# A change to a kernel

A Trainium2 kernel in Tile for eight cores. Each change is traced through the code before it is run; then its result is given, and at the end why.

## The reference

~~~python
import jax, jax.numpy as jnp
from jax import lax
import numpy as np
D_MODEL = 1024
BATCH = 1
SEQ = 512
DEPTH = 2
PLE_DIM = 256
N_MIXERS = 2
N_FOX_LAYERS = (DEPTH + 1) // 2
N_DIL_LAYERS = DEPTH // 2
FOX_HEADS = 16
FOX_HEAD_DIM = D_MODEL // FOX_HEADS
FOX_WIDTH = FOX_HEADS * FOX_HEAD_DIM
FOX_IN = 4 * FOX_WIDTH + FOX_HEADS
QUERY_BLOCK = 128
FORGET_BIAS_CENTER = 2.0
DIL_PATTERN = ((128, 1), (512, 4), (2048, 16))
DIL_GROUPS = len(DIL_PATTERN)
DIL_HEADS_PER_GROUP = 8
DIL_HEAD_DIM = D_MODEL // DIL_HEADS_PER_GROUP
DIL_HEADS = DIL_GROUPS * DIL_HEADS_PER_GROUP
DIL_QKV = DIL_HEADS * DIL_HEAD_DIM
DIL_WIDTH = DIL_HEADS_PER_GROUP * DIL_HEAD_DIM
DIL_IN = 3 * DIL_QKV + DIL_WIDTH
ALIBI_MAX_EXP = 8.0
RMS_EPS = 1e-6
kernel_name = "fox_dilated_hybrid_trunk"
def rms_norm(x, g):
    xf = x.astype(jnp.float32)
    y = xf * lax.rsqrt(jnp.mean(xf * xf, axis=-1, keepdims=True) + RMS_EPS)
    return (y * g.astype(jnp.float32)).astype(x.dtype)
def alibi_slopes(n):
    return 2.0 ** (-ALIBI_MAX_EXP * jnp.arange(1, n + 1, dtype=jnp.float32) / n)
def fox_mixer(h, w_in, b_f, w_out):
    B, S, _ = h.shape
    proj = h @ w_in
    q = proj[..., :FOX_WIDTH].reshape(B, S, FOX_HEADS, FOX_HEAD_DIM)
    k = proj[..., FOX_WIDTH:2 * FOX_WIDTH].reshape(B, S, FOX_HEADS, FOX_HEAD_DIM)
    v = proj[..., 2 * FOX_WIDTH:3 * FOX_WIDTH].reshape(B, S, FOX_HEADS, FOX_HEAD_DIM)
    z = proj[..., 3 * FOX_WIDTH:4 * FOX_WIDTH]
    f_logit = proj[..., 4 * FOX_WIDTH:]
    log_f = jax.nn.log_sigmoid((f_logit + b_f).astype(jnp.float32))
    c = jnp.cumsum(log_f, axis=1)
    nb = S // QUERY_BLOCK
    qb = q.reshape(B, nb, QUERY_BLOCK, FOX_HEADS, FOX_HEAD_DIM).transpose(1, 0, 2, 3, 4)
    cqb = c.reshape(B, nb, QUERY_BLOCK, FOX_HEADS).transpose(1, 0, 3, 2)
    qpos = jnp.arange(S).reshape(nb, QUERY_BLOCK)
    kpos = jnp.arange(S)
    ck = c.transpose(0, 2, 1)
    scale = FOX_HEAD_DIM ** -0.5
    def block(args):
        qi, ci, pi = args
        s = jnp.einsum('bqhd,bkhd->bhqk', qi, k).astype(jnp.float32) * scale
        s = s + ci[..., None] - ck[:, :, None, :]
        s = jnp.where((kpos[None, :] <= pi[:, None])[None, None], s, -jnp.inf)
        pr = jax.nn.softmax(s, axis=-1)
        return jnp.einsum('bhqk,bkhd->bqhd', pr.astype(v.dtype), v)
    o = lax.map(block, (qb, cqb, qpos))
    o = o.transpose(1, 0, 2, 3, 4).reshape(B, S, FOX_WIDTH)
    return (o * jax.nn.silu(z)) @ w_out
def dilated_window_attention(q, k, v, slopes, window, dilation):
    B, S, Hg, hd = q.shape
    L = S // dilation
    nW = window // dilation
    nb = -(-L // nW)
    Lp = nb * nW
    Bd = B * dilation
    def to_blocks(t):
        t = t.reshape(B, L, dilation, Hg, hd).transpose(0, 2, 1, 3, 4).reshape(Bd, L, Hg, hd)
        t = jnp.pad(t, ((0, 0), (0, Lp - L), (0, 0), (0, 0)))
        return t.reshape(Bd, nb, nW, Hg, hd)
    def with_prev(t):
        prev = jnp.pad(t, ((0, 0), (1, 0), (0, 0), (0, 0), (0, 0)))[:, :-1]
        return jnp.concatenate([prev, t], axis=2)
    qb = to_blocks(q)
    kk = with_prev(to_blocks(k))
    vv = with_prev(to_blocks(v))
    i = jnp.arange(nW)[:, None]
    j = jnp.arange(2 * nW)[None, :]
    dist = nW + i - j
    key_pos = (jnp.arange(nb)[:, None, None] - 1) * nW + j[None]
    valid = (dist >= 0)[None] & (dist <= nW)[None] & (key_pos >= 0)
    bias = -slopes.astype(jnp.float32)[:, None, None] * (dist * dilation).astype(jnp.float32)
    scale = hd ** -0.5
    s = jnp.einsum('znqhd,znkhd->znhqk', qb, kk).astype(jnp.float32) * scale + bias[None, None]
    s = jnp.where(valid[None, :, None], s, -jnp.inf)
    lse = jax.nn.logsumexp(s, axis=-1, keepdims=True)
    pr = jnp.exp(s - lse)
    o = jnp.einsum('znhqk,znkhd->znqhd', pr.astype(v.dtype), vv)
    o = o.reshape(Bd, Lp, Hg, hd)[:, :L]
    o = o.reshape(B, dilation, L, Hg, hd).transpose(0, 2, 1, 3, 4).reshape(B, S, Hg, hd)
    lse = lse[..., 0].transpose(0, 1, 3, 2).reshape(Bd, Lp, Hg)[:, :L]
    lse = lse.reshape(B, dilation, L, Hg).transpose(0, 2, 1, 3).reshape(B, S, Hg)
    return o, lse
def dilated_mixer(h, w_in, w_out):
    B, S, _ = h.shape
    proj = h @ w_in
    shp = (B, S, DIL_GROUPS, DIL_HEADS_PER_GROUP, DIL_HEAD_DIM)
    q = proj[..., :DIL_QKV].reshape(shp)
    k = proj[..., DIL_QKV:2 * DIL_QKV].reshape(shp)
    v = proj[..., 2 * DIL_QKV:3 * DIL_QKV].reshape(shp)
    z = proj[..., 3 * DIL_QKV:]
    slopes = alibi_slopes(DIL_HEADS).reshape(DIL_GROUPS, DIL_HEADS_PER_GROUP)
    outs, lses = [], []
    for g, (window, dilation) in enumerate(DIL_PATTERN):
        o, l = dilated_window_attention(q[:, :, g], k[:, :, g], v[:, :, g], slopes[g], window, dilation)
        outs.append(o)
        lses.append(l)
    wts = jax.nn.softmax(jnp.stack(lses), axis=0)
    o = jnp.sum(wts[..., None] * jnp.stack(outs).astype(jnp.float32), axis=0)
    o = o.astype(h.dtype).reshape(B, S, DIL_WIDTH)
    return (o * jax.nn.silu(z)) @ w_out
def setup_float32(seed: int = 0) -> dict:
    key = jax.random.key(0)
    ks = jax.random.split(key, 14)
    f32 = jnp.float32
    nrm = lambda k, shape, fan_in: jax.random.normal(k, shape, f32) * fan_in ** -0.5
    return {
        "x": jax.random.normal(ks[0], (BATCH, SEQ, D_MODEL), f32),
        "p": jax.random.normal(ks[1], (DEPTH, BATCH, SEQ, PLE_DIM), f32),
        "fox_norm": 1.0 + 0.02 * jax.random.normal(ks[2], (N_FOX_LAYERS, D_MODEL), f32),
        "fox_w_in": nrm(ks[3], (N_FOX_LAYERS, D_MODEL, FOX_IN), D_MODEL),
        "fox_b_f": FORGET_BIAS_CENTER + 0.5 * jax.random.normal(ks[4], (N_FOX_LAYERS, FOX_HEADS), f32),
        "fox_w_out": nrm(ks[5], (N_FOX_LAYERS, FOX_WIDTH, D_MODEL), FOX_WIDTH),
        "dil_norm": 1.0 + 0.02 * jax.random.normal(ks[6], (N_DIL_LAYERS, D_MODEL), f32),
        "dil_w_in": nrm(ks[7], (N_DIL_LAYERS, D_MODEL, DIL_IN), D_MODEL),
        "dil_w_out": nrm(ks[8], (N_DIL_LAYERS, DIL_WIDTH, D_MODEL), DIL_WIDTH),
        "ple_w_up": nrm(ks[9], (DEPTH, PLE_DIM, D_MODEL), PLE_DIM),
        "ple_w_gate": nrm(ks[10], (DEPTH, D_MODEL, D_MODEL), D_MODEL),
        "final_norm": 1.0 + 0.02 * jax.random.normal(ks[11], (D_MODEL,), f32),
    }
def reference_float32(x, p, fox_norm, fox_w_in, fox_b_f, fox_w_out, dil_norm, dil_w_in, dil_w_out,
              ple_w_up, ple_w_gate, final_norm):
    h = x
    for i in range(DEPTH):
        j = i // N_MIXERS
        if i % N_MIXERS == 0:
            h = h + fox_mixer(rms_norm(h, fox_norm[j]), fox_w_in[j], fox_b_f[j], fox_w_out[j])
        else:
            h = h + dilated_mixer(rms_norm(h, dil_norm[j]), dil_w_in[j], dil_w_out[j])
        h = h + (p[i] @ ple_w_up[i]) * jax.nn.sigmoid(h @ ple_w_gate[i])
    return rms_norm(h, final_norm)
_drawn_inputs = setup_float32
def setup_float32(seed=0):
    import zlib
    import numpy as np
    out = dict(_drawn_inputs(seed))
    spreads = {}
    factors = {'fox_norm': 7.237, 'dil_norm': 8.0, 'final_norm': 2.831}
    for name, (base, spread) in spreads.items():
        noise = np.random.default_rng([zlib.crc32(name.encode()), seed]).standard_normal(out[name].shape)
        drawn = base * np.exp(spread * noise) if base else spread * noise
        out[name] = __import__('jax').numpy.asarray(drawn.astype(out[name].dtype))
    for name, factor in factors.items():
        out[name] = (out[name] * factor).astype(out[name].dtype)
    return out
def setup_inputs():
    return {k: jnp.asarray(v).astype(jnp.bfloat16) for k, v in setup_float32(0).items()}
def reference(**inputs):
    out = reference_float32(**{k: v.astype(jnp.float32) for k, v in inputs.items()})
    return jax.tree.map(lambda v: v.astype(jnp.bfloat16), out)
~~~

## The kernel

This version passes the check below.

~~~python
import numpy as np
import ml_dtypes
from concourse import mybir
import concourse.bass as bass
from concourse.libnrt import PhysicalAddress
from concourse.replica_groups import get_dma_mask_from_physical, logical_to_physical_core_id
BF = mybir.dt.bfloat16
HF = mybir.dt.float16
F32 = mybir.dt.float32
ACT = mybir.ActivationFunctionType
OP = mybir.AluOpType
ET = mybir.EngineType
GROUPS = [list(range(8))]
EPS = 1e-6
NEG = -1e30
def input_shard_spec():
    return {}
def _dil_bias():
    slopes = 2.0 ** (-8.0 * np.arange(1, 25, dtype=np.float64) / 24.0)
    i = np.arange(128)[:, None]
    j = np.arange(128)[None, :]
    tab = np.zeros((8, 128, 9, 128), np.float32)
    for c in range(8):
        for b in range(7):
            d = 4 * (i - j) + 3 - b
            tab[c, :, b] = np.where((d >= 0) & (d <= 128), -slopes[c] * d, NEG)
        d = 4 * (i - j)
        tab[c, :, 7] = np.where(d >= 0, -slopes[8 + c] * d, NEG)
        tab[c, :, 8] = np.where((d >= 0) & (d % 16 == 0), -slopes[16 + c] * d, NEG)
    return tab.reshape(8 * 128, 9 * 128)
def kernel(tc, ins, outs):
    nc = tc.nc
    out = outs[0]
    eye = np.eye(128, dtype=np.float32)
    tri = np.triu(np.ones((128, 128), np.float32))
    causal = np.where(tri.T > 0, 0.0, NEG)
    cst_b = nc.inline_tensor(np.concatenate([eye, causal, tri], axis=1).astype(ml_dtypes.bfloat16), name="cst_b")
    sel = np.zeros((6, 2, 128), np.float32)
    sel[0:3, 0] = 1.0
    sel[3:6, 1] = 1.0
    cst_s = nc.inline_tensor(sel.reshape(6, 256).astype(ml_dtypes.bfloat16), name="cst_s")
    dil_tab = nc.inline_tensor(_dil_bias(), name="dil_tab")
    def after(dma, gate):
        if gate is not None:
            tc.add_manual_dep(dma.ins, gate.ins.name, mybir.DependencyInfo(mybir.DependencyClass.Sync, mybir.DependencyReason.DATA), reason="keep the DMA queues free for the exchange")
        return dma
    with (
        tc.sbuf_pool(name="sb", bufs=1) as sb,
        tc.sbuf_pool(name="wk", bufs=2) as wk,
        tc.psum_pool(name="pp", bufs=8) as pp,
        tc.manual_schedule(engines={ET.SP, ET.PE, ET.Activation, ET.DVE, ET.Pool}),
    ):
        def bank(shape, dt, name):
            return pp.tile(shape, dt, name=name, tag="bank")
        x = sb.tile([128, 4, 1024], BF, name="x", tag="x")
        xsrc = ins["x"][0].rearrange("(t p) c -> t p c", p=128)
        cb = sb.tile([128, 384], BF, name="cb")
        gl = sb.tile([8, 128], BF, name="gl")
        nc.scalar.dma_start(out=x[:, 0, :], in_=xsrc[0])
        nc.scalar.dma_start(out=cb[:], in_=cst_b[:, :])
        identb, maskb = cb[:, 0:128], cb[:, 128:256]
        nc.scalar.dma_start(out=gl[:], in_=ins["fox_norm"][0].rearrange("(k p) -> k p", p=128))
        pid = nc.sync.partition_id()
        res, half = pid // 2, (pid % 2) * 64
        fsrc = ins["fox_w_in"][0, :, 0:4096].rearrange("(kt p) (s c) -> p kt s c", p=128, c=1024)
        fsrc2 = ins["fox_w_in"][0].rearrange("(kt p) c -> p kt c", p=128)
        wf = [sb.tile([128, 8, 128], BF, name=f"wf{s}") for s in range(4)]
        wff = sb.tile([128, 8, 2], BF, name="wff")
        def load_wf(s):
            nc.sync.dma_start(out=wf[s][:], in_=fsrc[:, :, s, bass.ds(pid * 128, 128)])
        selb = sb.tile([6, 2, 128], BF, name="selb")
        nc.scalar.dma_start(out=selb[:], in_=cst_s[:, :].rearrange("p (h c) -> p h c", h=2))
        load_wf(1)
        for t in range(1, 4):
            nc.sync.dma_start(out=x[:, t, :], in_=xsrc[t])
        nc.sync.dma_start(out=wff[:], in_=fsrc2[:, :, bass.ds(pid * 2 + 4096, 2)])
        bfb = sb.tile([128, 2], BF, name="bfb")
        nc.sync.dma_start(out=bfb[:], in_=ins["fox_b_f"][0:1, bass.ds(pid * 2, 2)].to_broadcast([128, 2]))
        load_wf(0)
        load_wf(2)
        load_wf(3)
        xs = sb.tile([64, 1024], BF, name="xs")
        psh = [sb.tile([64, 256], BF, name=f"psh{i}") for i in range(2)]
        wo, wg, wu = [], [], []
        def load_layer(i, w_out):
            nc.sync.dma_start(out=psh[i][:], in_=ins["p"][i, 0].rearrange("(i r) c -> i r c", r=4)[bass.ds(half, 64), bass.ds(res, 1), :])
            u = sb.tile([128, 2, 1024], BF, name=f"wu{i}", tag="wu")
            nc.sync.dma_start(out=u[:], in_=ins["ple_w_up"][i].rearrange("(kt p) c -> p kt c", p=128))
            a = sb.tile([128, 8, 1024], BF, name=f"wo{i}", tag="wo")
            asrc = w_out[0].rearrange("(kt p) c -> p kt c", p=128)
            g = sb.tile([128, 8, 1024], BF, name=f"wg{i}", tag="wg")
            gsrc = ins["ple_w_gate"][i].rearrange("(kt p) c -> p kt c", p=128)
            for d, s in ((a, asrc), (g, gsrc)):
                for q in range(4):
                    nc.sync.dma_start(out=d[:, 2 * q:2 * q + 2, :], in_=s[:, 2 * q:2 * q + 2, :])
            wo.append(a), wg.append(g), wu.append(u)
        nc.sync.dma_start(out=xs[:], in_=ins["x"][0].rearrange("(i r) c -> i r c", r=4)[bass.ds(half, 64), bass.ds(res, 1), :])
        load_layer(0, ins["fox_w_out"])
        gd = sb.tile([16, 128], BF, name="gd")
        nc.sync.dma_start(out=gd[0:8, :], in_=ins["dil_norm"][0].rearrange("(k p) -> k p", p=128))
        nc.sync.dma_start(out=gd[8:16, :], in_=ins["final_norm"][:].rearrange("(k p) -> k p", p=128))
        wd = sb.tile([128, 10, 8, 128], BF, name="wd")
        dsrc = ins["dil_w_in"][0].rearrange("(kt p) (s c) -> p kt s c", p=128, c=1024)
        def load_wd(s, gate):
            after(nc.sync.dma_start(out=wd[:, s], in_=dsrc[:, :, s, bass.ds(pid * 128, 128)]), gate)
        for s in (0, 3, 1, 4):
            load_wd(s, None)
        mhalf = sb.tile([128, 4], F32, name="mhalf")
        nc.gpsimd.memset(mhalf[:], -0.5)
        onesb = sb.tile([128, 512], BF, name="onesb")
        nc.vector.memset(onesb[:], 1.0)
        warm = sb.tile([128, 1], F32, name="warm")
        nc.scalar.activation(warm[:], mhalf[:, 0:1], ACT.Exp)
        onesf = sb.tile([128, 128], F32, name="onesf")
        nc.gpsimd.memset(onesf[:], 1.0)
        epsf = sb.tile([1, 128], F32, name="epsf")
        nc.gpsimd.memset(epsf[:], 1024 * EPS)
        v_sb = sb.tile([128, 4, 2, 65], HF, name="v_sb")
        nc.gpsimd.memset(v_sb[:, :, :, 64:65], 1.0)
        vd = sb.tile([128, 4, 3, 129], HF, name="vd")
        nc.gpsimd.memset(vd[:, :, :, 128:129], 2.0)
        identf = sb.tile([128, 128], F32, name="identf")
        nc.gpsimd.tensor_copy(identf[:], identb)
        identh = sb.tile([128, 128], HF, name="identh")
        nc.gpsimd.tensor_copy(identh[:], identb)
        def spin(n):
            scr = bank([128, 512], F32, "spin")
            for _ in range(n):
                nc.tensor.matmul(scr[:], lhsT=onesb[:, 0:128], rhs=onesb[:], start=True, stop=True, skip_group_check=True)
        spin(5)
        gp = bank([128, 8], BF, "gps")
        nc.tensor.transpose(gp[:], gl[:], identb[0:8, 0:8])
        gfox32 = sb.tile([128, 8], F32, name="gfox32")
        nc.vector.tensor_copy(gfox32[:], gp[:])
        gsc = sb.tile([128, 8], F32, name="gsc")
        gda = sb.tile([128, 8], F32, name="gda")
        ghi = sb.tile([128, 8], F32, name="ghi")
        glo = sb.tile([128, 8], F32, name="glo")
        nc.vector.tensor_scalar(gsc[:], gfox32[:], 2097153.0, None, OP.mult)
        nc.vector.tensor_tensor(gda[:], gsc[:], gfox32[:], OP.subtract)
        nc.vector.tensor_tensor(ghi[:], gsc[:], gda[:], OP.subtract)
        nc.vector.tensor_tensor(glo[:], gfox32[:], ghi[:], OP.subtract)
        whi = [sb.tile([128, 8, 128], HF, name=f"whi{s}", tag=f"hT{s}") for s in range(2)]
        wlo = [sb.tile([128, 8, 128], HF, name=f"wlo{s}", tag=f"hT{2+s}") for s in range(2)]
        def g_on_pool(dst, src, g, k0, k1):
            nc.gpsimd.tensor_tensor(dst[:, k0:k1], src[:, k0:k1], g[:, k0:k1].unsqueeze(2).to_broadcast([128, k1 - k0, 128]), OP.mult)
        ss = sb.tile([128, 5], F32, name="ss")
        rstd = sb.tile([128, 4], F32, name="rstd")
        msq = sb.tile([128, 4], F32, name="msq")
        hrstd = sb.tile([128, 4], F32, name="hrstd")
        xT = sb.tile([128, 8, 512], BF, name="xT", tag="xT")
        def xtrans(t, j0=0, j1=8):
            tp = bank([128, j1 - j0, 128], BF, "tp")
            for j in range(j0, j1):
                nc.tensor.transpose(tp[:, j - j0, :], x[:, t, 128 * j:128 * j + 128], identb)
            return tp
        kps = bank([128, 512], F32, "kps")
        def kmm(t):
            ts = slice(t * 128, (t + 1) * 128)
            for part in range(2):
                for kt in range(8):
                    nc.tensor.matmul(kps[:, ts], lhsT=(whi, wlo)[part][1][:, kt, :], rhs=xT[:, kt, ts],
                                     start=t == 0 and kt == 0 and part == 0, stop=kt == 7 and part == 1, skip_group_check=True)
        def junk():
            return wk.tile([128, 1024], BF, name="junk", tag="sm", bufs=4)
        tp0 = xtrans(0)
        nc.scalar.activation(junk()[:], x[:, 0, :], ACT.Square, accum_out=ss[:, 0:1])
        nc.vector.tensor_copy(xT[:, :, 0:128], tp0[:])
        spin(1)
        g_on_pool(wlo[1], wf[1], glo, 0, 8)
        for kt in range(8):
            nc.vector.tensor_scalar(whi[1][:, kt, :], wf[1][:, kt, :], ghi[:, kt:kt + 1], None, OP.mult)
        tp1 = xtrans(1)
        nc.scalar.activation(junk()[:], x[:, 1, :], ACT.Square, accum_out=ss[:, 1:2])
        nc.vector.tensor_copy(xT[:, :, 128:256], tp1[:])
        kmm(0)
        tp2 = xtrans(2)
        nc.scalar.activation(junk()[:], x[:, 2, :], ACT.Square, accum_out=ss[:, 2:3])
        nc.vector.tensor_copy(xT[:, :, 256:384], tp2[:])
        kmm(1)
        tp3 = [xtrans(3, 0, 4), xtrans(3, 4, 8)]
        nc.scalar.activation(junk()[:, 0:512], x[:, 3, 0:512], ACT.Square, accum_out=ss[:, 3:4])
        nc.vector.tensor_tensor_reduce(junk()[:, 0:512], x[:, 3, 512:1024], x[:, 3, 512:1024], 1.0, 0.0, OP.mult, OP.add, ss[:, 4:5])
        nc.scalar.copy(xT[:, 0:4, 384:512], tp3[0][:])
        nc.vector.tensor_copy(xT[:, 4:8, 384:512], tp3[1][:])
        nc.vector.tensor_tensor(ss[:, 3:4], ss[:, 3:4], ss[:, 4:5], OP.add)
        nc.vector.tensor_scalar(msq[:], ss[:, 0:4], 1.0 / 1024, EPS, OP.mult, OP.add)
        wfh = sb.tile([128, 8, 2], HF, name="wfh")
        nc.gpsimd.tensor_tensor(wfh[:], wff[:], gfox32[:].unsqueeze(2).to_broadcast([128, 8, 2]), OP.mult)
        nc.gpsimd.tensor_tensor(rstd[:], msq[:], mhalf[:], OP.pow)
        fps = bank([128, 4, 2], F32, "fps")
        kmm(2)
        for t in range(4):
            for kt in range(8):
                nc.tensor.matmul(fps[:, t, :], lhsT=xT[:, kt, t * 128:(t + 1) * 128], rhs=wfh[:, kt, :],
                                 start=t == 0 and kt == 0, stop=kt == 7, skip_group_check=True)
        kmm(3)
        for kt in range(8):
            nc.vector.tensor_scalar(whi[0][:, kt, :], wf[0][:, kt, :], ghi[:, kt:kt + 1], None, OP.mult)
        for kt in range(5):
            nc.scalar.activation(wlo[0][:, kt, :], wf[0][:, kt, :], ACT.Copy, scale=glo[:, kt:kt + 1])
        g_on_pool(wlo[0], wf[0], glo, 5, 8)
        wv = [sb.tile([128, 8, 128], HF, name=f"wvz{s}") for s in range(2)]
        for s in range(2):
            g_on_pool(wv[s], wf[2 + s], gfox32, 0, 8)
        y = sb.tile([128, 4, 2], F32, name="y")
        nc.vector.tensor_tensor(y[:], fps[:], rstd[:].unsqueeze(2).to_broadcast([128, 4, 2]), OP.mult)
        nc.vector.tensor_tensor(y[:], y[:], bfb[:].unsqueeze(1).to_broadcast([128, 4, 2]), OP.add)
        mn = sb.tile([128, 8], F32, name="mn")
        yf = y[:].rearrange("p t h -> p (t h)")
        nc.vector.scalar_tensor_tensor(mn[:], yf, -1.0, yf, OP.mult, OP.min)
        ee = sb.tile([128, 8], F32, name="ee")
        nc.scalar.activation(ee[:], mn[:], ACT.Exp)
        ll = sb.tile([128, 8], F32, name="ll")
        nc.scalar.activation(ll[:], ee[:], ACT.Ln, bias=1.0)
        nc.scalar.activation(warm[:], ll[:, 0:1], ACT.Exp, scale=-1.0)
        lf = sb.tile([128, 4, 2], F32, name="lf")
        l3 = sb.tile([128, 4, 2, 3], BF, name="l3")
        lr = sb.tile([128, 4, 2], F32, name="lr")
        cc_ = sb.tile([128, 4, 2], F32, name="cc_")
        qps = bank([128, 512], F32, "qps")
        def qmm(part, k0, k1):
            for kt in range(k0, k1):
                nc.tensor.matmul(qps[:], lhsT=(whi, wlo)[part][0][:, kt, :], rhs=xT[:, kt, :], start=kt == 0 and part == 0, stop=kt == 7 and part == 1)
        r3 = sb.tile([128, 4, 3], BF, name="r3")
        rr = sb.tile([128, 4], F32, name="rr")
        nc.vector.tensor_copy(r3[:, :, 0], rstd[:])
        nc.vector.tensor_tensor(rr[:], rstd[:], r3[:, :, 0], OP.subtract)
        nc.vector.tensor_copy(r3[:, :, 1], rr[:])
        nc.vector.tensor_tensor(r3[:, :, 2], rr[:], r3[:, :, 1], OP.subtract)
        nc.vector.tensor_scalar(hrstd[:], rstd[:], 0.5, None, OP.mult)
        qmm(0, 0, 4)
        rtp = bank([3, 512], BF, "rtp")
        for t in range(4):
            nc.tensor.transpose(rtp[:, t * 128:(t + 1) * 128], r3[:, t, :], identb)
        rT = sb.tile([3, 512], BF, name="rT")
        nc.vector.tensor_copy(rT[:], rtp[:])
        nc.vector.scalar_tensor_tensor(lf[:].rearrange("p t h -> p (t h)"), yf, 0.0, ll[:], OP.min, OP.subtract)
        nc.vector.tensor_copy(l3[:, :, :, 0], lf[:])
        nc.vector.tensor_tensor(lr[:], lf[:], l3[:, :, :, 0], OP.subtract)
        nc.vector.tensor_copy(l3[:, :, :, 1], lr[:])
        nc.vector.tensor_tensor(l3[:, :, :, 2], lr[:], l3[:, :, :, 1], OP.subtract)
        qmm(0, 4, 8)
        rb_ps = bank([128, 512], F32, "rb")
        nc.tensor.matmul(rb_ps[:], lhsT=onesb[0:3, 0:128], rhs=rT[:], start=True, stop=True)
        cps = bank([128, 4, 2, 3], F32, "cps")
        nc.tensor.matmul(cps[:].rearrange("p t h k -> p (t h k)"), lhsT=cb[:, 256:384], rhs=l3[:].rearrange("p t h k -> p (t h k)"), start=True, stop=False, skip_group_check=True)
        for t in range(3):
            src = l3[:, t].rearrange("p h k -> p (h k)").unsqueeze(1).to_broadcast([128, 3 - t, 6])
            nc.tensor.matmul(cps[:, t + 1:4].rearrange("p t h k -> p t (h k)"), lhsT=onesb[:, 0:128], rhs=src, start=False, stop=t == 2, skip_group_check=True)
        rbc = sb.tile([128, 512], F32, name="rbc")
        nc.vector.tensor_copy(rbc[:], rb_ps[:])
        c3 = sb.tile([128, 4, 2, 3], BF, name="c3")
        cr = sb.tile([128, 4, 2], F32, name="cr")
        nc.vector.tensor_reduce(cc_[:], cps[:], axis=mybir.AxisListType.X, op=OP.add)
        nc.vector.tensor_scalar(c3[:, :, :, 0], cc_[:], -1.0, None, OP.mult)
        nc.vector.scalar_tensor_tensor(cr[:], cc_[:], -1.0, c3[:, :, :, 0], OP.mult, OP.subtract)
        nc.vector.tensor_copy(c3[:, :, :, 1], cr[:])
        nc.vector.tensor_tensor(c3[:, :, :, 2], cr[:], c3[:, :, :, 1], OP.subtract)
        kf = sb.tile([128, 512], F32, name="kf")
        nc.vector.tensor_tensor(kf[:], kps[:], rbc[:], OP.mult)
        qmm(1, 0, 4)
        ctp = bank([6, 512], BF, "ctp")
        for t in range(4):
            nc.tensor.transpose(ctp[:, t * 128:(t + 1) * 128], c3[:, t].rearrange("p h k -> p (h k)"), identb)
        cT = sb.tile([6, 512], BF, name="cT")
        nc.scalar.copy(cT[:], ctp[:])
        qmm(1, 4, 8)
        qf = sb.tile([128, 512], F32, name="qf")
        for cs in (slice(384, 512), slice(0, 384)):
            nc.vector.scalar_tensor_tensor(qf[:, cs], qps[:, cs], 0.125, rbc[:, cs], OP.mult, OP.mult)
        ncb = sb.tile([128, 2, 512], F32, name="ncb", tag="ncb")
        for h in range(2):
            cp = bank([128, 512], F32, "np_")
            nc.tensor.matmul(cp[:], lhsT=selb[:, h, :], rhs=cT[:], start=True, stop=True)
            if h == 0:
                nc.vector.tensor_copy(ncb[:, h, :], cp[:])
            else:
                nc.scalar.copy(ncb[:, h, :], cp[:])
        sz = sb.tile([128, 4, 128], F32, name="sz")
        gated = sb.tile([128, 4, 128], HF, name="gated")
        gT = sb.tile([128, 512], HF, name="gT")
        prs, pTs, sps, vps, ops_, rds = {}, {}, {}, {}, {}, {}
        def vz(t):
            vp = bank([128, 2, 128], F32, "vp")
            for s in range(2):
                for kt in range(8):
                    nc.tensor.matmul(vp[:, s, :], lhsT=xT[:, kt, t * 128:(t + 1) * 128], rhs=wv[s][:, kt, :], start=s == 0 and kt == 0, stop=kt == 7, skip_group_check=True)
            vps[t] = vp
        def vz_out(t):
            vp = vps[t]
            nc.scalar.activation(v_sb[:, t, :, 0:64], vp[:, 0, :].rearrange("p (h d) -> p h d", h=2), ACT.Copy, scale=rstd[:, t:t + 1])
            nc.scalar.activation(sz[:, t, :], vp[:, 1, :], ACT.Tanh, scale=hrstd[:, t:t + 1])
        def vz_gate(t):
            nc.vector.scalar_tensor_tensor(sz[:, t, :], sz[:, t, :], 1.0, vps[t][:, 1, :], OP.add, OP.mult)
            if t < 2:
                nc.gpsimd.tensor_scalar(sz[:, t, :], sz[:, t, :], hrstd[:, t:t + 1], None, OP.mult)
        def scores(t):
            n = 128 * (t + 1)
            sp = [bank([128, 512], F32, "sp") for _ in range(2)]
            for h in range(2):
                hs = slice(64 * h, 64 * h + 64)
                nc.tensor.matmul(sp[h][:, 0:n], lhsT=qf[hs, t * 128:(t + 1) * 128], rhs=kf[hs, 0:n], start=True, stop=False)
            for h in range(2):
                nc.tensor.matmul(sp[h][:, n - 128:n], lhsT=identb, rhs=maskb, start=False, stop=True)
            sps[t] = sp
        def softmax(t):
            n = 128 * (t + 1)
            for h in range(2):
                sm = wk.tile([128, 512], F32, name="sm", tag="sm", bufs=4)
                mx = wk.tile([128, 1], F32, name="mx", bufs=4)
                nc.vector.tensor_tensor_reduce(sm[:, 0:n], sps[t][h][:, 0:n], ncb[:, h, 0:n], -1.0, 3e38, OP.add, OP.min, mx[:])
                pr = wk.tile([128, 512], HF, name="pr", tag="pr", bufs=8)
                nc.scalar.activation(pr[:, 0:n], sm[:, 0:n], ACT.Exp, bias=mx[:], scale=-1.0)
                prs[t, h] = pr
        def ptrans(t, act=False):
            n = 128 * (t + 1)
            pT = wk.tile([128, 2, 512], HF, name="pT", tag="pT", bufs=4)
            for h in range(2):
                tp = bank([128, 512], HF, "tph")
                for b in range(t + 1):
                    nc.tensor.transpose(tp[:, b * 128:(b + 1) * 128], prs[t, h][:, b * 128:(b + 1) * 128], identh[:])
                (nc.scalar.copy if act and h else nc.vector.tensor_copy)(pT[:, h, 0:n], tp[:, 0:n])
            pTs[t] = pT
        def pv(t):
            op = bank([128, 2, 65], F32, "op")
            for h in range(2):
                for b in range(t + 1):
                    nc.tensor.matmul(op[:, h, :], lhsT=pTs[t][:, h, b * 128:(b + 1) * 128], rhs=v_sb[:, b, h, :], start=h == 0 and b == 0, stop=b == t, skip_group_check=True)
            ops_[t] = op
        def gate_r(*ts):
            for t in ts:
                rds[t] = wk.tile([128, 2], F32, name="rd", bufs=4)
                nc.vector.reciprocal(rds[t][:], ops_[t][:, :, 64])
        def gate_s(t):
            nc.vector.tensor_scalar(rds[t][:], rds[t][:], hrstd[:, t:t + 1], None, OP.mult)
        def gate_o(t):
            for h in range(2):
                nc.vector.scalar_tensor_tensor(gated[:, t, 64 * h:64 * h + 64], ops_[t][:, h, 0:64], rds[t][:, h:h + 1], sz[:, t, 64 * h:64 * h + 64], OP.mult, OP.mult)
        def gtrans(t):
            tp = bank([128, 128], HF, "tg")
            nc.tensor.transpose(tp[:], gated[:, t, :], identh[:])
            nc.scalar.copy(gT[:].rearrange("p (r i) -> p r i", r=4)[:, :, 32 * t:32 * t + 32], tp[:].rearrange("p (i r) -> p r i", r=4))
        squ = sb.tile([128, 8, 64], BF, name="squ")
        sqh = sb.tile([128, 8, 64], BF, name="sqh")
        inv0 = sb.tile([128, 1], F32, name="inv0")
        s0 = sb.tile([64, 1], F32, name="s0")
        s0t = bank([128, 512], F32, "s0p")
        s0p = s0t[:, 0:1]
        def colsum(dst, src, n=2, stop=False):
            for h in range(n):
                nc.tensor.matmul(dst[64 * h:64 * h + 64], lhsT=src, rhs=onesb[:, 0:1], start=False, stop=stop, skip_group_check=True)
        HALF = (4, 5)
        PIECES = ((0, 1), (1, 2), (2, 4), (4, 6), (6, 8))
        def tail_pre(i, residual, mid=lambda: None):
            hp = [bank([128, n, 64], F32, "hp") for n in (HALF[i], 8 - HALF[i])]
            residual(hp)
            tp = bank([128, 2, 64], BF, "tpl")
            for kk in range(2):
                nc.tensor.transpose(tp[:, kk, :], psh[i][:, kk * 128:(kk + 1) * 128], identb[0:64, 0:64])
            mid()
            pT = sb.tile([128, 2, 64], BF, name=f"plT{i}")
            nc.vector.tensor_copy(pT[:], tp[:])
            up = bank([128, 8, 64], F32, "up")
            for j in range(8):
                for kk in range(2):
                    nc.tensor.matmul(up[:, j, :], lhsT=wu[i][:, kk, 128 * j:128 * j + 128], rhs=pT[:, kk, :], start=j == 0 and kk == 0, stop=kk == 1, skip_group_check=True)
            ups = sb.tile([128, 8, 64], F32, name="ups")
            if i == 0:
                nc.scalar.activation(squ[:], up[:], ACT.Square)
            nc.vector.tensor_scalar(ups[:], up[:], 0.5, None, OP.mult)
            if i == 0:
                nc.tensor.matmul(s0p, lhsT=epsf[:], rhs=onesf[0:1, 0:1], start=True, stop=False, skip_group_check=True)
                spin(2)
                for kt in range(8):
                    colsum(s0p, squ[:, kt, :])
            return hp, ups
        def tail_post(i, ga, hp, ups, send=None):
            h1b = sb.tile([128, 8, 64], BF, name="h1b")
            n0 = HALF[i]
            gps = [bank([128, n, 64], F32, "gp") for n in (n0, 8 - n0)]
            def gmm(kh, j0, j1):
                for jo in range(j0, j1):
                    for k in range(4 * kh, 4 * kh + 4):
                        nc.tensor.matmul(gps[jo // n0][:, jo % n0, :], lhsT=wg[i][:, k, 128 * jo:128 * jo + 128], rhs=h1b[:, k, :], start=k == 0 and jo % n0 == 0, stop=k == 7, skip_group_check=True)
            for j in range(8):
                for kt in range(8):
                    nc.tensor.matmul(hp[j // n0][:, j % n0, :], lhsT=wo[i][:, kt, 128 * j:128 * j + 128], rhs=ga[:, kt, :], start=False, stop=kt == 7, skip_group_check=True)
                if j == n0 - 1:
                    nc.scalar.copy(h1b[:, 0:n0, :], hp[0][:])
            nc.vector.tensor_copy(h1b[:, n0:8, :], hp[1][:])
            if i == 0:
                nc.scalar.activation(sqh[:, 0:4], h1b[:, 0:4], ACT.Square)
                nc.scalar.activation(sqh[:, 4:8], h1b[:, 4:8], ACT.Square)
                nc.vector.tensor_tensor(sqh[:, 0:4], sqh[:, 0:4], sqh[:, 4:8], OP.add)
                gmm(0, 0, 6)
                gmm(1, 0, 4)
                gmm(0, 6, 8)
                for kt in range(4):
                    colsum(s0p, sqh[:, kt, :], 1, kt == 3)
                gmm(1, 4, 8)
            else:
                gmm(0, 0, 8)
                gmm(1, 0, 8)
            th = sb.tile([128, 8, 64], F32, name="th")
            h2 = sb.tile([128, 8, 64], F32, name=f"h2_{i}")
            sq = sb.tile([128, 8, 64], BF, name="sq")
            sp = bank([128, 1], F32, "ssq")
            nc.tensor.matmul(sp[:], lhsT=epsf[:], rhs=onesf[0:1, 0:1], start=True, stop=False, skip_group_check=True)
            qs = (slice(0, n0), slice(n0, 8))
            rs = sb.tile([128, 1], F32, name="rs")
            ms = sb.tile([128, 1], F32, name="ms")
            def th_(q):
                nc.scalar.activation(th[:, qs[q]], gps[q][:], ACT.Tanh, scale=0.5)
            def up_(q):
                nc.vector.scalar_tensor_tensor(th[:, qs[q]], th[:, qs[q]], 1.0, ups[:, qs[q]], OP.add, OP.mult)
            def h2_(q):
                nc.vector.tensor_tensor(h2[:, qs[q]], th[:, qs[q]], hp[q][:], OP.add)
                nc.scalar.activation(sq[:, qs[q]], h2[:, qs[q]], ACT.Square)
            def ssq(q):
                for j in range(8)[qs[q]]:
                    colsum(sp, sq[:, j, :], 1 if i else 2, j == 7)
            if i == 0:
                m0 = sb.tile([128, 1], F32, name="m0")
                th_(0)
                nc.scalar.copy(m0[0:64], s0p[0:64])
                nc.gpsimd.tensor_tensor(s0[:], m0[0:64], mhalf[0:64, 0:1], OP.pow)
                th_(1)
                for kt in range(4):
                    nc.tensor.matmul(s0p[64:128], lhsT=sqh[:, kt, :], rhs=onesb[:, 0:1], start=False, stop=kt == 3, skip_group_check=True)
                rp = s0t[:, 64:128]
                nc.tensor.matmul(rp, lhsT=s0[:].to_broadcast([64, 128]), rhs=identf[0:64, 0:64], start=False, stop=True, skip_group_check=True)
                spin(6)
                up_(0)
                h2_(0)
                hn = sb.tile([128, 8, 64], HF, name="hn")
                for q, (j0, j1) in enumerate(PIECES):
                    for j in range(j0, j1):
                        nc.vector.scalar_tensor_tensor(hn[:, j], h2[:, j], g32[:, 0, j:j + 1], rp, OP.mult, OP.mult)
                    send(q, hn[:, j0:j1, :].rearrange("p a b -> p (a b)"))
                    if j1 == 4:
                        up_(1)
                        h2_(1)
                nc.scalar.copy(m0[64:128], s0p[64:128])
                nc.vector.reciprocal(inv0[:], m0[:])
                ssq(0)
                return h2, (sp, ms, rs, inv0, ssq)
            hg = sb.tile([128, 8, 64], BF, name="hg")
            th_(0)
            th_(1)
            up_(0)
            up_(1)
            h2_(0)
            h2_(1)
            spin(3)
            ssq(0)
            ssq(1)
            for q in range(2):
                nc.vector.tensor_tensor(hg[:, qs[q]], h2[:, qs[q]], g32[:, i, qs[q]].unsqueeze(2).to_broadcast([128, len(range(8)[qs[q]]), 64]), OP.mult)
            nc.scalar.copy(ms[:], sp[:])
            nc.gpsimd.tensor_tensor(rs[:], ms[:], mhalf[:, 0:1], OP.pow)
            hrow = sb.tile([64, 8, 128], BF, name="hrow")
            tps = [bank([64, n, 128], BF, "tpo") for n in (5, 3)]
            for j in range(8):
                nc.tensor.transpose(tps[j // 5][:, j % 5, :], hg[:, j, :], identb)
            nc.vector.tensor_scalar(hrow[:, 0:5], tps[0][:], rs[0:64], None, OP.mult)
            nc.scalar.activation(hrow[:, 5:8], tps[1][:], ACT.Copy, scale=rs[0:64])
            return None, hrow
        def scale_out(sp, ms, rs, inv0, ssq):
            cown = sb.tile([128, 65], F32, name="cown")
            ssq(1)
            qk(1, 2)
            nc.scalar.copy(ms[:], sp[:])
            nc.gpsimd.tensor_tensor(ms[:], ms[:], inv0[:], OP.mult)
            nc.gpsimd.tensor_tensor(cown[:, 64:65], ms[:], mhalf[:, 0:1], OP.pow)
            cp = bank([128, 64], F32, "cp")
            nc.tensor.matmul(cp[:], lhsT=cown[0:64, 64:65].to_broadcast([64, 128]), rhs=identf[0:64, 0:64], start=True, stop=True)
            nc.scalar.copy(cown[:, 0:64], cp[:])
            return cown
        def a2a(src, name):
            ga = sb.tile([128, 8, 64], HF, name=name)
            with tc.collective(replica_groups=GROUPS, shared_outs=[ga[:]], sems=1) as cc:
                (recv,) = cc.sems
                inc = cc.remote_dma_broadcast_einops(ga[:], src[:].rearrange("p (s f) -> p s f", s=8), remote_sem=recv, rearrange="R p S f -> S p R f")
                cc.wait_inc(recv, inc, acquire=[ga[:]])
            return ga
        def res0(hp):
            for j in range(8):
                nc.tensor.matmul(hp[j // 4][:, j % 4, :], lhsT=xs[:, 128 * j:128 * j + 128], rhs=identb[0:64, 0:64], start=j % 4 == 0, stop=False, skip_group_check=True)
        g32 = sb.tile([128, 2, 8], F32, name="g32")
        scores(3)
        softmax(3)
        scores(0)
        softmax(0)
        scores(1)
        softmax(1)
        scores(2)
        softmax(2)
        vz(0)
        vz_out(0)
        vz(1)
        vz_out(1)
        ptrans(3)
        ptrans(0)
        ptrans(1)
        vz_gate(0)
        vz_gate(1)
        ptrans(2, True)
        vz(2)
        vz_out(2)
        pv(0)
        pv(1)
        gate_r(0, 1)
        gate_o(0)
        gate_o(1)
        vz(3)
        vz_out(3)
        pv(2)
        vz_gate(2)
        gate_r(2)
        gtrans(0)
        gtrans(1)
        gate_s(2)
        pv(3)
        gate_o(2)
        gate_r(3)
        vz_gate(3)
        gate_s(3)
        spin(3)
        gate_o(3)
        gdp = bank([128, 16], BF, "gdp")
        nc.tensor.transpose(gdp[:], gd[:], identb[0:16, 0:16])
        def mid0():
            gtrans(2)
            gtrans(3)
        hp, ups = tail_pre(0, res0, mid0)
        nc.scalar.activation(g32[:].rearrange("p a b -> p (a b)"), gdp[:], ACT.Copy, scale=32.0)
        ga = a2a(gT, "ga0")
        mark = sb.tile([128, 1], F32, name="mark")
        gate = nc.gpsimd.memset(mark[:], 0.0)
        for n, s in enumerate((2, 5, 6)):
            load_wd(s, gate if n == 0 else None)
        hT = [sb.tile([128, 2, 8, 64] if q == 0 else [128, 8, 2, 64], HF, name=f"hT{q}", tag=f"hT{q}") for q in range(4)]
        def hTk(k):
            return hT[0][:, k] if k < 2 else hT[k // 2][:, :, k % 2, :]
        call = sb.tile([128, 8, 65], F32, name="call")
        landing = [hT[0][:, 0], hT[0][:, 1]] + [h[:].rearrange("p r a b -> p r (a b)") for h in hT[1:]] + [call[:]]
        qd = sb.tile([128, 3, 4, 128], HF, name="qd")
        kd = sb.tile([128, 3, 4, 128], HF, name="kd")
        def qk(j0, j1):
            for s in (0, 3, 1, 4, 2, 5):
                for j in range(j0, j1):
                    nc.tensor.matmul(qkp[s][:], lhsT=wd[:, s, j, :], rhs=hTk(j), start=j == 0, stop=j == 7)
        with tc.collective(replica_groups=GROUPS, shared_outs=landing, sems=6) as cc:
            def send(q, src):
                inc = cc.remote_dma_broadcast_einops(landing[q], src, remote_sem=cc.sems[q], repeat="R p f -> S p R f")
                cc.wait_inc(cc.sems[q], inc, acquire=[landing[q]])
            h2, scales = tail_post(0, ga, hp, ups, send)
            qkp = [bank([128, 8, 64], F32, "qkp") for _ in range(6)]
            qk(0, 1)
            send(5, scale_out(*scales)[:])
            gate = nc.gpsimd.memset(mark[:], 1.0)
        fin = [sb.tile([64, 4, 1024], BF, name=f"fin{r}", tag=("x", "xT")[r]) for r in range(2)]
        for f in fin:
            nc.gpsimd.memset(f[:], 0.0)
        for j0, j1 in PIECES[2:]:
            qk(j0, j1)
        ct = sb.tile([128, 2, 4], F32, name="ct")
        call2 = call[:, :, 0:64].rearrange("p (r h) i -> p r h i", h=2)
        for h in range(2):
            hs = slice(64 * h, 64 * h + 64)
            col = call[hs, :, 64].rearrange("p (r h) -> p h r", h=2)[:, h]
            nc.scalar.copy(ct[hs, 0], col)
            nc.scalar.activation(ct[hs, 1], col, ACT.Copy, scale=0.5)
        for n, s in enumerate((7, 8, 9)):
            load_wd(s, gate if n == 0 else None)
        bm = sb.tile([128, 1152], F32, name="bm", tag="ncb")
        nc.sync.dma_start(out=bm[:], in_=dil_tab[bass.ds(pid * 128, 128), :])
        load_layer(1, ins["dil_w_out"])
        for s in (0, 3, 1, 4, 2, 5):
            src = qkp[s][:].rearrange("p (r h) i -> p r h i", h=2)
            if s < 3:
                nc.vector.scalar_tensor_tensor(qd[:, s].rearrange("p r (h i) -> p r h i", h=2), src, float(128.0 ** -0.5), call2, OP.mult, OP.mult)
            else:
                nc.vector.tensor_tensor(kd[:, s - 3].rearrange("p r (h i) -> p r h i", h=2), src, call2, OP.mult)
        szd = sb.tile([128, 4, 128], F32, name="szd")
        gatd = sb.tile([128, 4, 128], HF, name="gatd")
        gTd = sb.tile([128, 512], HF, name="gTd")
        dpr, dpT, dzps, dst_, dops = {}, {}, {}, {}, {}
        def dv(r):
            vp = bank([128, 384], F32, "dvp")
            for k in range(8):
                for h in range(2):
                    nc.tensor.matmul(vp[64 * h:64 * h + 64, :], lhsT=hTk(k)[:, 2 * r + h, :], rhs=wd[:, 6:9, k, :],
                                     start=k == 0, stop=k == 7, skip_group_check=True)
            nc.scalar.activation(vd[:, r, :, 0:128], vp[:].rearrange("p (g d) -> p g d", g=3), ACT.Copy, scale=ct[:, 0, r:r + 1])
        def dz(*rs_):
            zp = bank([128, 2, 128], F32, "dzp")
            for n, r in enumerate(rs_):
                for k in range(8):
                    for h in range(2):
                        nc.tensor.matmul(zp[64 * h:64 * h + 64, n, :], lhsT=hTk(k)[:, 2 * r + h, :], rhs=wd[:, 9, k, :],
                                         start=n == 0 and k == 0, stop=k == 7, skip_group_check=True)
            for n, r in enumerate(rs_):
                nc.scalar.activation(szd[:, r, :], zp[:, n, :], ACT.Tanh, scale=ct[:, 1, r:r + 1])
            dzps[rs_] = zp
        def dzg(*rs_):
            for n, r in enumerate(rs_):
                nc.vector.scalar_tensor_tensor(szd[:, r, :], szd[:, r, :], 1.0, dzps[rs_][:, n, :], OP.add, OP.mult)
                nc.gpsimd.tensor_scalar(szd[:, r, :], szd[:, r, :], ct[:, 0, r:r + 1], None, OP.mult)
        def dscore(r):
            sa = bank([128, 512], F32, "sa")
            nc.tensor.matmul(sa[:], lhsT=qd[:, 0, r, :], rhs=kd[:, 0].rearrange("p r i -> p (r i)"), start=True, stop=True)
            sc = bank([128, 2, 128], F32, "sc")
            for g in (1, 2):
                nc.tensor.matmul(sc[:, g - 1, :], lhsT=qd[:, g, r, :], rhs=kd[:, g, r, :], start=g == 1, stop=True, skip_group_check=True)
            dst_[r] = (sa, sc, wk.tile([128, 768], F32, name="smd", tag="sm", bufs=4), wk.tile([128, 1], F32, name="ma", bufs=4), wk.tile([128, 1], F32, name="mxd", bufs=4))
        def dmax(*rs_):
            for r in rs_:
                sa, sc, sm, ma, mx = dst_[r]
                nc.vector.tensor_tensor_reduce(sm[:, 0:512], sa[:], bm[:, (3 - r) * 128:(7 - r) * 128], -1.0, 3e38, OP.add, OP.min, ma[:])
            for r in rs_:
                sa, sc, sm, ma, mx = dst_[r]
                nc.vector.tensor_tensor_reduce(sm[:, 512:768], sc[:].rearrange("p a b -> p (a b)"), bm[:, 896:1152], -1.0, ma[:], OP.add, OP.min, mx[:])
        def dexp(r):
            sa, sc, sm, ma, mx = dst_[r]
            pr = wk.tile([128, 768], HF, name="prd", tag="pr", bufs=8)
            nc.scalar.activation(pr[:], sm[:], ACT.Exp, bias=mx[:], scale=-1.0)
            dpr[r] = pr
        def dtrans(r, on_act=False):
            tp = bank([128, 6, 128], HF, "tpd")
            for b in range(6):
                nc.tensor.transpose(tp[:, b, :], dpr[r][:, b * 128:(b + 1) * 128], identh[:])
            pT = wk.tile([128, 6, 128], HF, name="pTd", tag="pT", bufs=4)
            (nc.scalar.copy if on_act else nc.vector.tensor_copy)(pT[:], tp[:])
            dpT[r] = pT
        def dpv(r):
            op = bank([128, 129], F32, "opd")
            for b in range(6):
                rhs = vd[:, b, 0, :] if b < 4 else vd[:, r, b - 3, :]
                nc.tensor.matmul(op[:], lhsT=dpT[r][:, b, :], rhs=rhs, start=b == 0, stop=b == 5)
            dops[r] = op
        def dgate(*rs_):
            rds = {}
            for r in rs_:
                rds[r] = wk.tile([128, 1], F32, name="rdd", bufs=4)
                nc.vector.reciprocal(rds[r][:], dops[r][:, 128:129])
            for r in rs_:
                nc.vector.scalar_tensor_tensor(gatd[:, r, :], dops[r][:, 0:128], rds[r][:], szd[:, r, :], OP.mult, OP.mult)
        def dgt(r):
            tp = bank([128, 128], HF, "tgd")
            nc.tensor.transpose(tp[:], gatd[:, r, :], identh[:])
            (nc.vector.tensor_copy if r == 3 else nc.scalar.copy)(gTd[:, r * 128:(r + 1) * 128], tp[:])
        def res1(hp):
            for q in range(2):
                nc.tensor.matmul(hp[q][:].rearrange("p a b -> p (a b)"), lhsT=identf[:], rhs=h2[:, (0, 5)[q]:(5, 8)[q]].rearrange("p a b -> p (a b)"), start=True, stop=False, skip_group_check=True)
                if q == 0:
                    dgt(2)
                    dgt(3)
        dv(0)
        dscore(0)
        dscore(1)
        dmax(0, 1)
        dexp(0)
        dexp(1)
        dv(1)
        dscore(2)
        dscore(3)
        dmax(2, 3)
        dexp(2)
        dexp(3)
        dv(2)
        dz(0, 1)
        dtrans(0)
        dzg(0, 1)
        dtrans(1)
        dv(3)
        dz(2, 3)
        dtrans(2)
        dzg(2, 3)
        dtrans(3, True)
        dpv(0)
        dpv(1)
        dgate(0, 1)
        dpv(2)
        dpv(3)
        dgate(2, 3)
        dgt(0)
        dgt(1)
        hp, ups = tail_pre(1, res1)
        ga = a2a(gTd, "ga1")
        with tc.collective(replica_groups=GROUPS, shared_outs=[f[:] for f in fin], sems=8) as cc:
            _, hrow = tail_post(1, ga, hp, ups)
            src = hrow[:].rearrange("p a b -> p (a b)")
            for arm in tc.SwitchCoreId([ET.Pool]):
                rank = arm.logical % 8
                ends = [logical_to_physical_core_id(arm.logical - rank + r, arm.node_id_4) for r in range(8)]
                masks = [get_dma_mask_from_physical(p, ends[0]) for p in ends]
                to = PhysicalAddress.from_phys(ends[0], node_id=arm.node_id_4)
                cc.remote_dma(fin[rank // 4][:, rank % 4, :], src, remote_sem=cc.sems[rank], pid=to.pnc, routing_id=to.rid, dma_engine_mask=masks[rank])
                if rank == 0:
                    for r in range(8):
                        cc.wait_inc(cc.sems[r], bin(masks[r]).count("1"), acquire=[fin[r // 4][:, r % 4, :]])
        ov = out[0].rearrange("(b i r) c -> i r b c", b=2, r=4)
        nc.sync.dma_start(out=ov[:, 0, 0, :], in_=hrow[:].rearrange("p a b -> p (a b)"))
        for r, eng in ((1, nc.scalar), (4, nc.sync), (5, nc.scalar), (2, nc.gpsimd), (3, nc.sync), (6, nc.scalar), (7, nc.gpsimd)):
            eng.dma_start(out=ov[:, r // 2, r % 2, :], in_=fin[r // 4][:, r % 4, :])
~~~

## The check

Each version is built for the chip and then run in the instruction-level simulator with its race detector on. The run must end, and the outputs must be finite and agree with the reference within bounds. A version can fail by a data race, a semaphore race, a deadlock, NaN or inf, wrong values, a read of memory that it has not written, or a refusal by the build. The simulator fills memory that was never written with NaN and refuses most reads of bytes that still belong to an earlier tile. Tile gives a tile its slot at its first write; tiles of one tag take their slots in the order in which the code first writes them, while other ready work may be reordered; a deadlock over slots is found when the kernel is built.

## Change 1, to the kernel above

~~~diff
--- before.py
+++ after.py
@@ -281,19 +281,24 @@
         gated = sb.tile([128, 4, 128], HF, name="gated")
         gT = sb.tile([128, 512], HF, name="gT")
         prs, pTs, sps, vps, ops_, rds = {}, {}, {}, {}, {}, {}
+        def vz_half(t, s, vp):
+            for kt in range(8):
+                nc.tensor.matmul(vp, lhsT=xT[:, kt, t * 128:(t + 1) * 128], rhs=wv[s][:, kt, :], start=kt == 0 and (s == 0 or t == 3), stop=kt == 7, skip_group_check=True)
         def vz(t):
             vp = bank([128, 2, 128], F32, "vp")
+            vps[t] = vp[:, 0, :], vp[:, 1, :]
             for s in range(2):
-                for kt in range(8):
-                    nc.tensor.matmul(vp[:, s, :], lhsT=xT[:, kt, t * 128:(t + 1) * 128], rhs=wv[s][:, kt, :], start=s == 0 and kt == 0, stop=kt == 7, skip_group_check=True)
-            vps[t] = vp
+                vz_half(t, s, vps[t][s])
+        def v_out(t):
+            nc.scalar.activation(v_sb[:, t, :, 0:64], vps[t][0].rearrange("p (h d) -> p h d", h=2), ACT.Copy, scale=rstd[:, t:t + 1])
+        def z_out(t):
+            nc.scalar.activation(sz[:, t, :], vps[t][1], ACT.Tanh, scale=hrstd[:, t:t + 1])
         def vz_out(t):
-            vp = vps[t]
-            nc.scalar.activation(v_sb[:, t, :, 0:64], vp[:, 0, :].rearrange("p (h d) -> p h d", h=2), ACT.Copy, scale=rstd[:, t:t + 1])
-            nc.scalar.activation(sz[:, t, :], vp[:, 1, :], ACT.Tanh, scale=hrstd[:, t:t + 1])
+            v_out(t)
+            z_out(t)
         def vz_gate(t):
-            nc.vector.scalar_tensor_tensor(sz[:, t, :], sz[:, t, :], 1.0, vps[t][:, 1, :], OP.add, OP.mult)
-            if t < 2:
+            nc.vector.scalar_tensor_tensor(sz[:, t, :], sz[:, t, :], 1.0, vps[t][1], OP.add, OP.mult)
+            if t < 3:
                 nc.gpsimd.tensor_scalar(sz[:, t, :], sz[:, t, :], hrstd[:, t:t + 1], None, OP.mult)
         def scores(t):
             n = 128 * (t + 1)
@@ -400,8 +405,10 @@
                     colsum(s0p, sqh[:, kt, :], 1, kt == 3)
                 gmm(1, 4, 8)
             else:
-                gmm(0, 0, 8)
-                gmm(1, 0, 8)
+                gmm(0, 0, 6)
+                gmm(1, 0, 5)
+                gmm(0, 6, 8)
+                gmm(1, 5, 8)
             th = sb.tile([128, 8, 64], F32, name="th")
             h2 = sb.tile([128, 8, 64], F32, name=f"h2_{i}")
             sq = sb.tile([128, 8, 64], BF, name="sq")
@@ -430,7 +437,7 @@
                     nc.tensor.matmul(s0p[64:128], lhsT=sqh[:, kt, :], rhs=onesb[:, 0:1], start=False, stop=kt == 3, skip_group_check=True)
                 rp = s0t[:, 64:128]
                 nc.tensor.matmul(rp, lhsT=s0[:].to_broadcast([64, 128]), rhs=identf[0:64, 0:64], start=False, stop=True, skip_group_check=True)
-                spin(6)
+                spin(4)
                 up_(0)
                 h2_(0)
                 hn = sb.tile([128, 8, 64], HF, name="hn")
@@ -443,14 +450,13 @@
                         h2_(1)
                 nc.scalar.copy(m0[64:128], s0p[64:128])
                 nc.vector.reciprocal(inv0[:], m0[:])
-                ssq(0)
                 return h2, (sp, ms, rs, inv0, ssq)
             hg = sb.tile([128, 8, 64], BF, name="hg")
             th_(0)
             th_(1)
             up_(0)
+            h2_(0)
             up_(1)
-            h2_(0)
             h2_(1)
             spin(3)
             ssq(0)
@@ -468,6 +474,7 @@
             return None, hrow
         def scale_out(sp, ms, rs, inv0, ssq):
             cown = sb.tile([128, 65], F32, name="cown")
+            ssq(0)
             ssq(1)
             qk(1, 2)
             nc.scalar.copy(ms[:], sp[:])
@@ -512,17 +519,20 @@
         pv(1)
         gate_r(0, 1)
         gate_o(0)
+        vz_gate(2)
         gate_o(1)
-        vz(3)
-        vz_out(3)
+        vps[3] = [bank([128, 128], F32, "vp3") for _ in range(2)]
+        vps[3] = [b[:] for b in vps[3]]
+        vz_half(3, 0, vps[3][0])
+        v_out(3)
         pv(2)
-        vz_gate(2)
         gate_r(2)
+        vz_half(3, 1, vps[3][1])
+        z_out(3)
         gtrans(0)
         gtrans(1)
-        gate_s(2)
+        gate_o(2)
         pv(3)
-        gate_o(2)
         gate_r(3)
         vz_gate(3)
         gate_s(3)
~~~

### Trace

1. The hunks in order.
 - `vz` splits into `vz_half(t, s, vp)`, and `vps[t]` becomes a pair of views. `vz_out` becomes `v_out` + `z_out`. The Pool multiply in `vz_gate` widens from `t < 2` to `t < 3`, touching `sz[:, 2]`.
 - In `tail_post(1)` the gate matmuls run as `gmm(0,0,6)`, `gmm(1,0,5)`, `gmm(0,6,8)`, `gmm(1,5,8)` over the two `gp` banks.
 - `spin(6)` becomes `spin(4)`: one scratch bank.
 - `ssq(0)` leaves the layer-0 end of `tail_post` and enters `scale_out` (PSUM tile `sp`, reads `sq`).
 - Layer 1: `h2_(0)` now precedes `up_(1)`.
 - Fox schedule: `vz_gate(2)` is earlier, token 3 gets two `"vp3"` banks, its halves surround `pv(2)`, `gate_s(2)` goes, and `gate_o(2)` precedes `pv(3)`.

2. Start flags of `vz_half`: `start=kt == 0 and (s == 0 or t == 3)`. For t=0: s=0, kt=0 starts, which clears the bank's bits and overwrites columns 0-127. At s=0, kt=1..7 it accumulates. At s=1, kt=0 has no start; columns 128-255 have clear bits, so it overwrites, and kt=1..7 adds. For t=2 the pattern is the same. For t=3 each half owns a bank, and both s=0 and s=1 start at kt=0. Would a missing start at t=3, s=1 add onto an old bank? It could, where that bank's bits are still set, but `or t == 3` supplies it. The Trainium skill's PSUM page gives the same rule: a start clears a 2 KiB bank on the written quadrants.

3. Shapes and names. `vps[t] = vp[:, 0, :], vp[:, 1, :]` gives two [128,128] views. In `v_out`, `vps[t][0].rearrange("p (h d) -> p h d", h=2)` gives [128,2,64], matching `v_sb[:, t, :, 0:64]`. For t=3, `[b[:] for b in vps[3]]` turns the tiles into [128,128] views, so the same code fits. `vz_half(3, 0, vps[3][0])` runs before `v_out(3)`, and `vz_half(3, 1, ...)` before `z_out(3)`. Each read has its writer under the same name.

4. Scaling of token 2. Earlier: `sz = (tanh+1)*z_psum`, and `gate_s(2)` scaled `rds[2]` by `hrstd`. Now Pool does `sz[:, 2] *= hrstd[:, 2:3]`, and `gate_o(2)` multiplies by the unscaled reciprocal. The factor appears exactly once. Is it doubled for token 3? `t < 3` excludes 3 and `gate_s(3)` stays, so once there too. Pool operands `sz` and `hrstd` are SBUF, which Pool may access; the PSUM view is read only by the Vector instruction, which has a single PSUM input.

5. Does `gate_o(2)` race the Pool multiply? `gate_o(2)` reads `sz[:, 2, ...]` after Pool writes it in program order, and Tile tracks that RAW and generates the semaphore. Pool's multiply waits on the Vector write likewise. The Vector queue runs `gate_o(0)`, `vz_gate(2)`, `gate_o(1)`, `gate_r(2)`, `gate_o(2)`; Pool waits for `vz_gate(2)`, which itself depends only on `z_out(2)`, issued before `pv(0)`. No cycle.

6. Engine orders around token 3.
 - PE: `vz_half(3,0)`, `pv(2)`, `vz_half(3,1)`, `gtrans(0)`, `gtrans(1)`, `pv(3)`.
 - ACT: `v_out(3)`, `z_out(3)`, then the two `gT` copies.
 - DVE: `gate_r(2)`, `gate_o(2)`, `gate_r(3)`, `vz_gate(3)`, `gate_s(3)`, `gate_o(3)`.
 
 `pv(3)` reads `v_sb[:, 3]`, written by `v_out(3)`. `gtrans(0)` reads `gated[:, 0]` from `gate_o(0)`, already earlier on DVE. Every arrow goes from an earlier line to a later one.

7. Bank collision: while ACT reads vp3 half 0, PE writes op2 and vp3 half 1. With a shared bank that would be a collision, but there are now two tiles, and two live tiles of tag `bank` never share a bank. `z_out(3)` and `vz_gate(3)` read half 1 on ACT and DVE, but the Vector instruction also reads `sz[:, 3]`, which `z_out(3)` writes, so the two are ordered.

8. PSUM slots, 8 in all. Candidates around the first write of op3: vp2, op0, op1, vp3a, op2, vp3b, tg0, tg1, op3, nine if none were freed. Does op3 starve? `vz_gate(2)` ends vp2, `gate_o(0)` and `gate_o(1)` end op0 and op1, and `v_out(3)` ends vp3a, all before `pv(3)` in the text and needing no later PE instruction. So at most five are needed: op2, vp3b, tg0, tg1, op3. Is vp3b, made early but first written after op2, a problem? A slot is given at first write, so it holds nothing until then. At `tail_pre`, `vz_gate(3)` and `gate_o(3)` have ended vp3b and op3; live there are gdp, hp×2, up, s0t, and passing tpl, tg and spin tiles, of which tpl and tg end with copies that precede `up`. That fits 8 and closes.

9. `gmm` in layer 1, `n0` = 5. `gmm(0,0,6)`: jo=0, k=0 starts `gps[0]`; jo=1..4 overwrite on clear bits; jo=5 (5%5=0), k=0 starts `gps[1]` column block 0. `gmm(1,0,5)` adds k=4..7 to jo 0..4. `gmm(0,6,8)`: jo=6,7 have jo%5=1,2, so no start; their bits were cleared at jo=5, so k=0 overwrites. `gmm(1,5,8)` finishes jo=5,6,7. Does any start arrive after a partial sum in its bank? Only jo=0 and jo=5 start, each first in its bank. All 64 (jo, k) pairs are covered once. `h1b[:, 0:5]` comes from ACT and `[:, 5:8]` from DVE, both written ahead of the calls.

10. Layer-1 tail order: `up_(0)`, `h2_(0)`, `up_(1)`, `h2_(1)`. `h2_(0)` reads `th[:, 0:5]` and `hp[0]`, both complete. `up_(1)` needs `th_(1)`, which stands earlier. `ssq(0)` and `ssq(1)` follow both squares. The results are identical.

11. `ssq(0)` move. The chain on `sp`: the `epsf` matmul with start in `tail_post`, then `ssq(0)`, `ssq(1)`, then `nc.scalar.copy(ms[:], sp[:])`. `HALF[0]` = 4, so `ssq(0)` does j=0..3 and `ssq(1)` j=4..7, with stop at j=7. Could the intervening `qk(0, 1)` clear `sp`'s bits? Its starts fall in the six `qkp` banks, and `sp` is live throughout, so it keeps its own bank. Count: sp + 6 qkp + cp = 8; `sp` lived until that `ms` copy before too, so demand is unchanged. hp, gp, s0t and up must be free by then: `h2_`, `th_`, the `hn` instructions and the `m0` copies all precede and need no PE work after `qk`. `ssq` is passed in the returned tuple, so the closure reaches `scale_out`.

12. Cross-core waiting: `qk(0, 1)` on PE waits for `landing[0]`. Each core's `send(0)` depends on `h2_(0)` and `rp`, not on `ssq(0)`, so no core waits for another's postponed matmuls. `sq` is not rewritten until layer 1, and Tile orders that reuse.

13. `spin(4)`: a scratch bank nobody reads; only the delay changes. The remote writes are held by the collective's semaphores, not by the count of spins.

14. Weighing. No fault surfaced. The riskiest new access is the start-less accumulation into `gps[1]` at jo=6,7 between partial groups, closed by `start=k == 0 and jo % n0 == 0` clearing that bank once, at jo=5. Next is the token-2 scale moved to Pool, closed by removing `gate_s(2)`. Slot pressure has slack at each new tile. The forecast is that the version passes.

Verdict before the run: it passes the check (chance of passing: 93 in 100).

### Result

The version passed the check.

## Why change 1 passed

A near version gave wrong values:

~~~text
AssertionError: relative error 7.543565e-01 > 2e-2
assert 0.754356533838185 < 0.02
~~~

From that version to this one:

~~~diff
--- before.py
+++ after.py
@@ -520,4 +520,5 @@
         gate_r(0, 1)
         gate_o(0)
+        vz_gate(2)
         gate_o(1)
         vps[3] = [bank([128, 128], F32, "vp3") for _ in range(2)]
~~~

The risky place is the gate of token block 2, because its `hrstd` factor moved from a Vector instruction to a Pool one. The change deletes `gate_s(2)`, so `rds[2]` no longer carries `hrstd`; the factor must now come from `if t < 3:` inside `vz_gate`. That works only if `vz_gate(2)` is still called before `gate_o(2)` reads `sz[:, 2]`.

The new call between `gate_o(0)` and `gate_o(1)` does this. `z_out(2)` leaves tanh(z/2) in `sz`; the Vector instruction adds 1 and multiplies by the raw `vps[2][1]`, and Pool multiplies by `hrstd`, which gives silu(z). Tile orders these writes and the later read through the recorded accesses to `sz`.

The near version differs by that one line. Without it, `gate_o(2)` still reads written, finite data, but that data is only the tanh: the plus one, the z factor and the `hrstd` scale are all missing for block 2. Nothing is unwritten or unordered, so the run reaches the comparison and reports `relative error 7.543565e-01 > 2e-2`.

The rule comes from the code's algebra: each gate needs every factor once. The remaining edits keep their sums: the layer-1 `gmm` order covers all 64 pairs with one start per bank, and `ssq(0)` still precedes `ssq(1)` and the copy of `sp`.

The trace in hindsight. The forecast was right. Steps 4 and 5 decided it: one `hrstd` factor for block 2, and `vz_gate(2)` ahead of `gate_o(2)` on the Vector queue. The near run confirms that this call carries the result.

Step 4 is false in "the PSUM view is read only by the Vector instruction": `z_out` reads the same view on ScalarE for its Tanh; the conclusion that Pool reads no PSUM stands. Step 7 is false in "With a shared bank that would be a collision": Tile orders two engines' accesses to one bank within a tensor, so a shared bank would have cost waiting. Step 12 is false in "so no core waits for another's postponed matmuls": `send(5, scale_out(*scales)[:])` carries `cown`, which is computed from `sp` after `ssq(0)`, so every core's reads of `call` wait for the peers' postponed matmuls. That closes no cycle, because `send(0)` needs neither `ssq(0)` nor `call`.

The counts of nine candidate banks, five needed, eight in `scale_out` and 64 `gmm` pairs recount correctly. The pass settles the slot and ordering doubts for the simulator; a chip run is not run.

To carry over. When a scale factor moves from one operand to another and its helper call moves too, write out the product for each block index and check that every factor appears exactly once before the read that consumes it.
